# A change to a kernel

A Trainium2 kernel in Tile for eight cores. Each change is traced through the code before it is run; then its result is given, and at the end why.

## The inputs

From the reference program:

~~~python
D_MODEL = 2048
BATCH = 1
SEQ = 256
DEPTH = 1
RMS_EPS = 1e-6
ATTN_HEADS = 16
ATTN_HEAD_DIM = 128
Q_LORA = 512
KV_LORA = 256
IDX_HEADS = 16
IDX_DIM = 64
INDEX_TOPK = 256
Q_BLOCK = 128
SSM_EXPAND = 2
SSM_INNER = SSM_EXPAND * D_MODEL
SSM_HEAD_DIM = 64
SSM_HEADS = SSM_INNER // SSM_HEAD_DIM
SSM_GROUPS = 8
SSM_HEADS_PER_GROUP = SSM_HEADS // SSM_GROUPS
SSM_STATE = 128
SSM_CONV = 4
SSM_CONV_DIM = SSM_INNER + 2 * SSM_GROUPS * SSM_STATE
SSM_CHUNK = 256
PEER_HEADS = 8
PEER_NKEYS = 128
PEER_EXPERTS = PEER_NKEYS * PEER_NKEYS
PEER_KEY_DIM = 128
PEER_TOPK = 16
PEER_BLOCK = 128
IN_WIDTHS = (Q_LORA, KV_LORA, IDX_DIM, IDX_HEADS, SSM_INNER, SSM_CONV_DIM, SSM_HEADS, D_MODEL, D_MODEL)
IN_WIDTH = sum(IN_WIDTHS)
IN_OFFSETS = tuple(int(o) for o in np.cumsum(IN_WIDTHS)[:-1])
kernel_name = "hybrid_dsa_mamba2_peer_block"
~~~

The reference program's inputs, by name, type and shape, before any split over the cores:

~~~text
x: bfloat16 [1, 256, 2048]
g_norm1: bfloat16 [1, 2048]
w_in: bfloat16 [1, 2048, 15248]
g_cq: bfloat16 [1, 512]
g_ckv: bfloat16 [1, 256]
w_uq: bfloat16 [1, 512, 2048]
w_ukv: bfloat16 [1, 256, 4096]
g_qn: bfloat16 [1, 128]
g_kn: bfloat16 [1, 128]
w_iq: bfloat16 [1, 512, 1024]
w_o_attn: bfloat16 [1, 2048, 2048]
conv_w: bfloat16 [1, 4, 6144]
conv_b: bfloat16 [1, 6144]
dt_bias: bfloat16 [1, 64]
a_log: bfloat16 [1, 64]
d_skip: bfloat16 [1, 64]
g_ssm: bfloat16 [1, 4096]
w_o_ssm: bfloat16 [1, 4096, 2048]
w_out: bfloat16 [1, 2048, 2048]
g_norm2: bfloat16 [1, 2048]
w_peer_q: bfloat16 [1, 2048, 2048]
peer_keys: bfloat16 [1, 8, 2, 128, 128]
peer_u: bfloat16 [1, 16384, 2048]
peer_v: bfloat16 [1, 16384, 2048]
~~~

## The kernel

This version passes the check below. Parts that the changes do not touch are left out, as marked.

~~~python
import ml_dtypes
import numpy as np
from concourse import bass, mybir
BF = mybir.dt.bfloat16
F32 = mybir.dt.float32
U32 = mybir.dt.uint32
ALU = mybir.AluOpType
ACT = mybir.ActivationFunctionType
AX = mybir.AxisListType
G8 = [list(range(8))]
EIGHT = ("core_a", "core_b", "hbm")
EPS = 1e-6
NEG = -1.0e30
SENT = -3.0e38
KB = 1024
def input_shard_spec():
    col = (None, None, EIGHT)
    row = (None, EIGHT)
    return {
# ... lines 20 to 22 left out
        "dt_bias": row, "a_log": row, "d_skip": row, "g_ssm": row, "g_norm2": row,
    }
def _tables():
# ... lines 26 to 29 left out
        for tt in range(2):
# ... lines 31 to 39 left out
    fold = np.tile(np.eye(32, dtype=np.float32), (4, 1))
    hm = np.repeat(np.eye(4, dtype=np.float32), 32, axis=0)
    iota = np.tile(np.arange(128, dtype=np.float32), (128, 1))
    const = np.concatenate([ident, np.ones((128, 128), np.float32), fold, hm, iota], axis=1)
    tri = np.where(np.arange(128)[:, None] > np.arange(128)[None, :], NEG, 0.0).astype(np.float32)
    fold8 = np.tile(np.eye(16, dtype=np.float32), (8, 1))
# ... lines 46 to 49 left out
    constb = np.concatenate([ident, 0.5 * ident, tri, tri, fold8, selrow.reshape(128, 1024)], axis=1)
    return per_core, np.ascontiguousarray(const), constb.astype(ml_dtypes.bfloat16)
def kernel(tc, ins, outs):
    nc = tc.nc
    V, S, P, T, SY = nc.vector, nc.scalar, nc.gpsimd, nc.tensor, nc.sync
# ... lines 55 to 58 left out
    constb_d = nc.inline_tensor(constb_np, name="consttb")
    with tc.manual_schedule(engines={mybir.EngineType.PE, mybir.EngineType.DVE, mybir.EngineType.Activation, mybir.EngineType.Pool}), tc.sbuf_pool(name="small", bufs=1) as sm, tc.sbuf_pool(name="arena", bufs=1) as ar, \
            tc.psum_pool(name="pa", bufs=3) as ppa, tc.psum_pool(name="pf", bufs=5) as ppf:
        def at(shape, dtype, off, name, bufs=1):
            return ar.tile(shape, dtype, name=name, offset=off, bufs=bufs)
        def pa(shape, dtype=F32):
            return ppa.tile(shape, dtype, name="pa", tag="pa")
        def pf(shape, dtype=F32):
            return ppf.tile(shape, dtype, name="pf", tag="pf")
# ... lines 68 to 74 left out
        class Region:
            def __init__(self, lo, hi):
                self.cur, self.hi = lo, hi
            def __call__(self, shape, dtype, name, bufs=1):
# ... lines 79 to 81 left out
                assert self.cur <= self.hi, (name, self.cur, self.hi)
# ... lines 83 to 86 left out
        def ld(out, in_, depth=3, behind=None):
            i = SY.dma_start(out=out, in_=in_).ins
            if behind is not None:
                tc.add_manual_dep(i, behind.ins.name, SYNC, reason="behind a send")
            if chain:
                tc.add_manual_dep(i, chain[-1].name, ORDER, reason="load order")
            if len(chain) >= depth:
                tc.add_manual_dep(i, chain[-depth].name, SYNC, reason="load depth")
            chain.append(i)
            return i
        RA = Region(0, 64 * KB)
        RM = Region(152 * KB, 184 * KB)
        constb = sm.tile([128, constb_np.shape[1]], BF, name="constb")
        S.dma_start(out=constb[:, 0:256], in_=constb_d[:, 0:256])
        identb, identh = constb[:, 0:128], constb[:, 128:256]
        tri2 = constb[:, 256:512]
        fold8 = constb[:, 512:528]
        selrow = constb[:, 528:1552].rearrange("p (h m) -> p h m", h=8)
        xt = [at([128, 2048], BF, 128 * KB + tt * 4 * KB, f"xt{tt}") for tt in range(2)]
        x_d = ins["x"]
        w_in = ins["w_in"]
        for tt in range(2):
            ld(xt[tt][:], x_d[0, tt * 128:(tt + 1) * 128, :])
        vecs = sm.tile([46, 128], BF, name="vecs")
        S.dma_start(out=vecs[0:16, :], in_=ins["g_norm1"][0, :].rearrange("(k p) -> k p", p=128))
        wc = at([128, 16, 106], BF, 120 * KB, "wc")
        for q in range(2):
            ld(wc[:, 8 * q:8 * q + 8, :], w_in[0, 1024 * q:1024 * q + 1024, bass.ds(pid * 106, 106)].rearrange("(k p) c -> p k c", p=128))
# ... lines 115 to 120 left out
        def wslice(off, per, n):
            return w_in[0, :, bass.ds(pid * per + off, n)].rearrange("(k p) c -> p k c", p=128)
# ... lines 123 to 125 left out
        fold = const[:, 256:288]
        hm = const[:, 288:292]
        iota = const[:, 292:420]
        cw, cb = ins["conv_w"], ins["conv_b"]
        P.dma_start(out=vecs[36:40, :], in_=cw[0, :, bass.ds(pid * 128 + 4096, 128)])
        P.dma_start(out=vecs[40:41, :], in_=cb[0:1, bass.ds(pid * 128 + 4096, 128)])
        P.dma_start(out=vecs[41:45, :], in_=cw[0, :, bass.ds(pid * 128 + 5120, 128)])
        P.dma_start(out=vecs[45:46, :], in_=cb[0:1, bass.ds(pid * 128 + 5120, 128)])
# ... lines 134 to 136 left out
        P.dma_start(out=vecs[32:36, :], in_=cb[0, bass.ds(pid * 512, 512)].rearrange("(c p) -> c p", p=128))
        g2b = sm.tile([128, 2], BF, name="g2b")
        P.dma_start(out=g2b[:], in_=ins["g_norm2"][0, :].rearrange("(p z) -> p z", z=2))
        P.dma_start(out=const[:], in_=const_d[:])
        wdt = sm.tile([128, 16, 8], BF, name="wdt")
        ld(wdt[:], wslice(11088, 8, 8))
        hv = sm.tile([8, 2], BF, name="hv")
        SY.dma_start(out=hv[:, 0:1], in_=ins["dt_bias"][0, :].rearrange("(h o) -> h o", o=1))
        SY.dma_start(out=hv[:, 1:2], in_=ins["a_log"][0, :].rearrange("(h o) -> h o", o=1))
        wxs = [at([128, 16, 256], BF, 64 * KB + i * 8 * KB, f"wxs{i}") for i in range(2)]
        ld(wxs[0][:], wslice(4944, 512, 256))
        wbc = [at([128, 16, 128], BF, (80 + 4 * i) * KB, f"wbc{i}") for i in range(2)]
# ... lines 149 to 152 left out
        cins = [RM([128, 259], BF, f"cin{i}") for i in range(6)]
# ... lines 154 to 165 left out
        wiq = RA([128, 4, 1024], BF, "wiq")
        rowv = RA([128, 512 + 256 + 128 + 128 + 512 + 8], BF, "rowv")
# ... lines 168 to 171 left out
        dcm = RA([8, 4, 256], F32, "dcm")
        percore = sm.tile([128, per_core_np.shape[2]], F32, name="percore")
        ld(percore[:], per_core_d[bass.ds(pid, 1), :, :].rearrange("a p f -> (a p) f"))
        selx = percore[:, 0:256].rearrange("p (t m) -> p t m", t=2)
# ... lines 176 to 187 stand in the diff
        junk = at([128, 2048], BF, 88 * KB, "junk")
        junk2 = at([128, 2048], BF, 92 * KB, "junk2")
        ssq = sm.tile([128, 2], F32, name="ssq")
        xb = [pf([128, 4, 256], BF) for _ in range(4)]
        for tt in range(2):
            for k in range(16):
                T.transpose(xb[k // 4][:, k % 4, tt * 128:(tt + 1) * 128], xt[tt][:, k * 128:(k + 1) * 128], identb)
            if tt == 0:
                T.transpose(gps[:], vecs[0:16, :], identb[0:16, 0:16])
                g1T = sm.tile([128, 16], F32, name="g1T")
                V.tensor_copy(g1T[:], gps[:])
                S.activation(junk[:], xt[0][:], ACT.Square, accum_out=ssq[:, 0:1])
        def gmul(k):
            g = g1T[:, k].unsqueeze(2).to_broadcast([128, 8, 106])
            V.tensor_tensor(wgh[:, k], wc[:, k], g, ALU.mult)
            P.tensor_tensor(wgf[:, k], wc[:, k], g, ALU.mult)
        def hts(lo, hi):
            for k in range(lo, hi):
                V.tensor_scalar(hT[:, k, :], xT[:, k, :], g1T[:, k:k + 1], None, ALU.mult)
        ka, kb_ = slice(0, 8), slice(8, 16)
        def xcopy(q):
            (V.tensor_copy if q == 1 else S.copy)(xT[:, 4 * q:4 * q + 4, :], xb[q][:])
# ... lines 210 to 218 left out
        lat = [pa([128, 106]) for _ in range(2)]
        vps = pf([128, 46], BF)
        for i, (w, k0) in enumerate(((wgh, 0), (wgh, 8), (wgl, 0), (wgl, 8))):
            if i == 2:
                T.transpose(vps[:], vecs[:], identb[0:46, 0:46])
# ... lines 224 to 230 stand in the diff
            return 36 + j if i == 4 else 41 + j if i == 5 else (16 + 4 * j + i if j < 4 else 32 + i)
        def cdiags(*ii):
# ... lines 233 to 244 stand in the diff
                if eng is None:
                    V.tensor_scalar(diag[:, tt, :], ident, col2[:, tt:tt + 1], None, ALU.mult)
                else:
                    eng.activation(diag[:, tt, :], ident, ACT.Copy, scale=col2[:, tt:tt + 1])
            return diag
        def bcast_mm(diag):
            b = pa([128, 256])
# ... lines 252 to 271 stand in the diff
        ld(xown[:], x_d[0, :, bass.ds(pid * 256, 256)].rearrange("(t p) c -> p t c", p=128))
        wz = [at([128, 8, 512], BF, (88 + 8 * i) * KB, f"wz{i}") for i in range(2)]
        for i in range(4):
            ld(wz[i // 2][:, 4 * (i % 2):4 * (i % 2) + 4, :],
               w_in[0, 512 * i:512 * i + 512, bass.ds(pid * 512 + 848, 512)].rearrange("(k p) c -> p k c", p=128))
        wg = [at([128, 16, 256], BF, (104 + 8 * i) * KB, f"wgate{i}") for i in range(2)]
        for i in range(2):
            for q in range(2):
                ld(wg[i][:, 8 * q:8 * q + 8, :],
# ... lines 281 to 283 left out
        def uload(j, behind=None):
            un[j] = at([128, 4, 512], BF, int(nat[j] * KB), f"un{j}")
            for g in range(4):
                ld(un[j][32 * g:32 * g + 32], ins["peer_u"][0, j * 128:(j + 1) * 128, 512 * g:512 * g + 512].rearrange("(m k) d -> k m d", k=32),
                   depth=8, behind=behind)
        def utrans(*jj):
            for j in jj:
                uT[j] = at([128, 8, 128, 2], BF, int((nat[j - 1] if j else 28) * KB), f"uT{j}")
                src = un[j][:].rearrange("p m d -> p (m d)").bitcast(U32).rearrange("p (m h b i) -> p m b h i", m=4, h=2, b=8)
                dst = uT[j][:].rearrange("p b e z -> p (b e z)").bitcast(U32).rearrange("p (b m k) -> p m b k", b=8, m=4)
                for m in range(4):
                    V.transpose(dst[:, m], src[:, m])
        uload(0)
        uload(1)
# ... lines 298 to 306 stand in the diff
        def cin(i, b):
            V.tensor_tensor(cins[i][:, 3:259], b[:], rstb[:], ALU.mult)
        def conv(i):
# ... lines 310 to 320 stand in the diff
        cdiags(5)
        cin(0, p0)
        dtp = pf([128, 2, 8])
        dtk = sm.tile([128, 2, 8], F32, name="dtk")
# ... lines 325 to 330 stand in the diff
        rsc = sm.tile([128, 2, 2], F32, name="rsc")
        WG = Region(WG0, WG0 + 18 * KB)
        cqn = [WG([128, 512], F32, f"cqn{tt}") for tt in range(2)]
        cqs = [[WG([128, 512], BF, f"cqs{i}_{tt}") for tt in range(2)] for i in range(2)]
# ... lines 335 to 339 left out
        for tt in range(2):
            S.activation(cj[:], call[tt][:, 0:512], ACT.Square, accum_out=ssc[:, 0, tt:tt + 1], scale=512.0 ** -0.5)
        for tt in range(2):
            V.tensor_copy(kx2[tt][:], call[tt][:, 768:832].unsqueeze(1).to_broadcast([128, 2, 64]))
        V.tensor_scalar(rsc[:, 0], ssc[:, 0], EPS, None, ALU.add)
        P.tensor_tensor(rsc[:, 0], rsc[:, 0], mhalf[:, 0:2], ALU.pow)
        p1 = proj(1)
        dtt = pf([8, 256])
        for tt in range(2):
            T.transpose(dtt[:, tt * 128:(tt + 1) * 128], dtk[:, tt, :], ident)
        V.tensor_copy(dcm[:, 1, :], dtt[:])
        kxp = pa([128, 256])
        for tt in range(2):
            T.transpose(kxp[:, tt * 128:(tt + 1) * 128], kx2[tt][:].rearrange("p a c -> p (a c)"), ident)
        wb = pa([128, 16])
        for tt in range(2):
            T.matmul(wb[:], lhsT=selx[:, tt, :], rhs=call[tt][:, 832:848], start=(tt == 0), stop=(tt == 1))
        for tt in range(2):
            S.activation(cj[:, 0:256], call[tt][:, 512:768], ACT.Square, accum_out=ssc[:, 1, tt:tt + 1], scale=256.0 ** -0.5)
        for tt in range(2):
            V.scalar_tensor_tensor(cqn[tt][:], call[tt][:, 0:512], rsc[:, 0, tt:tt + 1], rv["g_cq"], ALU.mult, ALU.mult)
# ... lines 361 to 363 left out
        for tt in range(2):
            V.tensor_tensor(cqs[1][tt][:], cqn[tt][:], cqs[0][tt][:], ALU.subtract)
        p4 = proj(4)
        sb = pa([128, 2, 4, 32])
# ... lines 368 to 372 left out
        V.tensor_tensor(kxT[1][:], kxp[:], kxT[0][:], ALU.subtract)
        nat[6], nat[7] = wuqo, RA.cur / KB
        csT = [RA([128, 4, 32], BF, f"csT{i}") for i in range(2)]
        S.copy(csT[0][:], sb[:, 0])
# ... lines 377 to 383 stand in the diff
        wm = sm.tile([128, 2, 2, 4], F32, name="wm")
        for z in range(2):
            V.tensor_tensor(wm[:, z], wb[:].rearrange("p (g a z) -> p z g a", g=2, a=4)[:, z], hm.unsqueeze(1).to_broadcast([128, 2, 4]), ALU.mult)
        w4 = sm.tile([128, 4], F32, name="w4")
        V.tensor_reduce(w4[:], wm[:].rearrange("p z g a -> p (z g) a"), AX.X, ALU.add)
        qb = pa([128, 8, 32])
        for h in range(8):
            n = 0
            for i in range(2):
                for k in range(4):
                    T.matmul(qb[:, h, :], lhsT=wiq[:, k, h * 128:(h + 1) * 128], rhs=csT[i][:, k, :], start=(n == 0), stop=(n == 7))
                    n += 1
        V.tensor_scalar(rsc[:, 1], ssc[:, 1], EPS, None, ALU.add)
        P.tensor_tensor(rsc[:, 1], rsc[:, 1], mhalf[:, 0:2], ALU.pow)
# ... lines 398 to 435 stand in the diff
        V.scalar_tensor_tensor(work[:], nonc, NEG, scp[:], ALU.mult, ALU.add)
        m8 = sm.tile([32, 8], F32, name="m8")
        V.tensor_copy(dct[:], dps[:])
        cdiags(2, 3)
# ... lines 440 to 444 left out
                yield
        tk = topk()
        def step(n=1):
            for _ in range(n):
# ... lines 449 to 456 stand in the diff
        for hp in range(4):
            b = pf([128, 2, 256])
            for i in range(2):
                T.matmul(b[:, i, :], lhsT=selrow[0:72, 2 * hp + i, :], rhs=dch[0:72, :], start=True, stop=False)
                T.matmul(b[:, i, :], lhsT=identb, rhs=tri2, start=False, stop=True)
            if hp == 1:
                p2 = proj(2)
            V.tensor_copy(c0b[:, 2 * hp:2 * hp + 2], b[:, :, 127])
            V.tensor_tensor(dif[:, :, 2 * hp:2 * hp + 2, :].rearrange("p t h u -> p h t u"), b[:].rearrange("p h (t u) -> p h t u", t=2),
                            dct[:, :, 1, 2 * hp:2 * hp + 2].rearrange("p t h -> p h t").unsqueeze(3).to_broadcast([128, 2, 2, 128]), ALU.subtract)
            step()
            S.activation(dec[:, :, 2 * hp:2 * hp + 2, :], dif[:, :, 2 * hp:2 * hp + 2, :], ACT.Exp)
            if hp == 2:
                cin(2, p2)
        p3 = proj(3)
        cbp = pf([128, 3, 128])
        for i, (s, t) in enumerate(((0, 0), (1, 1), (0, 1))):
            T.matmul(cbp[:, i, :], lhsT=bct[:, 0, s * 128:(s + 1) * 128], rhs=bct[:, 1, t * 128:(t + 1) * 128], start=True, stop=True)
        cbs = RM([128, 3, 128], BF, "cbs")
        S.copy(cbs[:], cbp[:])
        ex = sm.tile([128, 2, 8], F32, name="ex")
# ... lines 478 to 488 stand in the diff
        for tt in range(2):
            b = pa([128, 2, 4, 128], BF)
            for i in range(2):
                for c in range(4):
                    T.transpose(b[:, i, c, :], cqs[i][tt][:, c * 128:(c + 1) * 128], identb)
            S.copy(cqT[0][:, :, tt * 128:(tt + 1) * 128], b[:, 0])
            V.tensor_copy(cqT[1][:, :, tt * 128:(tt + 1) * 128], b[:, 1])
        b = pa([128, 2, 256])
        for tt in range(2):
            for c in range(2):
# ... lines 499 to 507 stand in the diff
        step()
        ss8 = sm.tile([128, 2, 4], F32, name="ss8")
        qkn0 = RA.cur
        qkn = [RA([128, 4, 128], F32, f"qkn{tt}") for tt in range(2)]
        vv = RA([128, 2, 2, 128], BF, "vv")
        rs8 = sm.tile([128, 2, 4], F32, name="rs8")
        def qkv(tt):
            qp = pa([128, 2, 128])
# ... lines 516 to 520 left out
            kp = pf([128, 2, 2, 128])
# ... lines 522 to 527 left out
        def qkss(tt, qp, kp):
            for j in range(2):
                S.activation(cj[:, 0:128], qp[:, j, :], ACT.Square, accum_out=ss8[:, tt, j:j + 1], scale=128.0 ** -0.5)
            for j in range(2):
                S.activation(cj[:, 0:128], kp[:, j, 0, :], ACT.Square, accum_out=ss8[:, tt, 2 + j:3 + j], scale=128.0 ** -0.5)
            S.copy(vv[:, tt], kp[:, :, 1, :])
            V.tensor_scalar(rs8[:, tt, :], ss8[:, tt, :], EPS, None, ALU.add)
            P.tensor_tensor(rs8[:, tt, :], rs8[:, tt, :], mhalf[:, 0:4], ALU.pow)
        def qknorm(tt, qp, kp):
            for j in range(2):
                V.scalar_tensor_tensor(qkn[tt][:, j, :], qp[:, j, :], rs8[:, tt, j:j + 1], gq[:], ALU.mult, ALU.mult)
            for j in range(2):
                V.scalar_tensor_tensor(qkn[tt][:, 2 + j, :], kp[:, j, 0, :], rs8[:, tt, 2 + j:3 + j], rv["g_kn"], ALU.mult, ALU.mult)
# ... lines 541 to 543 left out
        V.tensor_tensor(wd[0][:], dec[:, 0], cbs[:, 0:1, :].to_broadcast([128, 8, 128]), ALU.mult)
        step()
        qk1 = qkv(1)
        V.tensor_tensor(wd[1][:], dec[:, 1], cbs[:, 1:2, :].to_broadcast([128, 8, 128]), ALU.mult)
# ... lines 548 to 556 left out
        for q in range(4):
            ld(wos[:, 8 * q:8 * q + 8, :], ins["w_o_ssm"][0, 1024 * q:1024 * q + 1024, :].rearrange("(k p) c -> p k c", p=128))
        z2 = [RM([128, 512], F32, f"z2_{tt}") for tt in range(2)]
        def zproj(tt, lo=0, hi=16, zp=None):
            if zp is None:
                zp = pf([128, 512])
            for k in range(lo, hi):
                T.matmul(zp[:], lhsT=hT[:, k, tt * 128:(tt + 1) * 128], rhs=wz[k // 8][:, k % 8, :], start=(k == 0), stop=(k == 15))
            return zp
        def zgate(tt, zp):
            S.activation(z2[tt][:], zp[:], ACT.Silu, scale=rst[:, tt:tt + 1])
        thg = at([128, 4, 256], F32, 60 * KB, "thg")
        def gate(i, lo=0, hi=16, b=None):
            if b is None:
                b = pf([128, 256])
            for k in range(lo, hi):
                T.matmul(b[:], lhsT=wg[i // 2][:, k, (i % 2) * 128:(i % 2 + 1) * 128], rhs=hT[:, k, :], start=(k == 0), stop=(k == 15))
            return b
        def gtanh(i, b):
            V.tensor_tensor(thg[:, i, :], b[:], rstb[:], ALU.mult)
            S.activation(thg[:, i, :], thg[:, i, :], ACT.Tanh, scale=0.5)
        qkT = [RA([128, 4, 256], BF, f"qkT{i}") for i in range(2)]
        assert RA.cur <= 60 * KB, RA.cur / KB
        def qkt(w):
            b = pa([128, 2, 256])
# ... lines 582 to 595 left out
        def yout(tt):
            yp = pf([128, 512])
# ... lines 598 to 601 left out
        def ysq(tt):
            S.activation(yj[:], y2[tt][:], ACT.Square, accum_out=ssy[:, tt:tt + 1])
        def ypow(tt):
            V.tensor_scalar(msy[:, tt:tt + 1], ssy[:, tt:tt + 1], 1.0 / 512, EPS, ALU.mult, ALU.add)
            P.tensor_tensor(rsy[:, tt:tt + 1], msy[:, tt:tt + 1], mhalf[:, 0:1], ALU.pow)
        def ynorm(tt):
            V.scalar_tensor_tensor(yns[tt][:], y2[tt][:], rsy[:, tt:tt + 1], rv["g_ssm"], ALU.mult, ALU.mult)
        def ytrans(tt):
            b = pf([128, 4, 128], BF)
# ... lines 611 to 617 left out
        def attout(tt):
            pT = at([128, 2, 2, 128], BF, WG0 + (8 + tt) * KB, f"pT{tt}")
            tb = pa([128, 2, 2, 128], BF)
# ... lines 621 to 625 left out
        def attout2(tt, pT):
            ob = pa([128, 2, 128])
# ... lines 628 to 633 left out
        utrans(0)
# ... lines 635 to 637 left out
        for st in range(2):
            xp = pf([128, 512], BF)
# ... lines 640 to 642 left out
        qknorm(1, *qk1)
        for st in range(2):
            V.tensor_tensor(xdt[st][:], xtok[st][:], dct[:, st, 0, :].unsqueeze(2).to_broadcast([128, 8, 64]), ALU.mult)
            P.tensor_tensor(xd[st][:], xtok[st][:], rv["d_skip"].unsqueeze(2).to_broadcast([128, 8, 64]), ALU.mult)
# ... lines 647 to 653 stand in the diff
        with tc.collective(replica_groups=G8, shared_outs=[aall[:], sall[:, :, 0], sall[:, :, 1]], sems=3, stream="m") as cc:
            def e3a():
                n = cc.remote_dma_broadcast_einops(aall[:], atT[:].rearrange("p j t -> p (j t)"), remote_sem=cc.sems[2], repeat="R p f -> S p R f")
                cc.wait_inc(cc.sems[2], n, acquire=[aall[:]])
            def e3(tt):
                n = cc.remote_dma_broadcast_einops(sall[:, :, tt].rearrange("p r c t -> p r (c t)"), ysT[tt][:].rearrange("p c t -> p (c t)"),
# ... lines 660 to 670 stand in the diff
                b = pa([128, 2, 256])
                for j in range(2):
                    for n, (a, kk) in enumerate(((0, 0), (1, 0), (0, 1))):
                        T.matmul(b[:, j, 0:sl], lhsT=qkT[a][:, j, tt * 128:(tt + 1) * 128], rhs=qkT[kk][:, 2 + j, 0:sl], start=(n == 0), stop=(n == 2))
                lgb.append(b)
            for tt in range(2):
                sl = 128 * (tt + 1)
                V.scalar_tensor_tensor(lg[tt][:, :, 0:sl], mall[:, tt:tt + 1, 0:sl].to_broadcast([128, 2, sl]), NEG, lgb[tt][:, :, 0:sl], ALU.mult, ALU.add)
                V.tensor_reduce(mx[tt][:, 0, :], lg[tt][:, :, 0:sl], AX.X, ALU.max, negate=True)
                for j in range(2):
                    S.activation(lg[tt][:, j, 0:sl], lg[tt][:, j, 0:sl], ACT.Exp, bias=mx[tt][:, 0, j:j + 1], accum_out=mx[tt][:, 1, j:j + 1])
# ... lines 682 to 685 left out
                    V.tensor_scalar(pb[tt][:, j, 0:sl], lg[tt][:, j, 0:sl], mx[tt][:, 2, j:j + 1], None, ALU.mult)
            yp0 = yout(0)
            yp1 = yout(1)
            op = pf([128, 8, 64])
# ... lines 690 to 703 stand in the diff
            V.tensor_tensor(y2[1][:], z2[1][:], yof, ALU.mult)
            g1 = gate(1, 0, 8)
            attout2(0, pT0)
            gate_a = attout2(1, pT1)
            gate(1, 8, 16, g1)
            e3a()
            ysq(1)
# ... lines 711 to 717 left out
            gate_e3 = ytrans(1)
            e3(1)
        gtanh(2, g2_)
        utrans(1)
        g3 = gate(3)
        gtanh(3, g3)
        utrans(2)
        xTown = sm.tile([128, 2, 2, 128], BF, name="xTown")
        xps = pf([128, 2, 2, 128], BF)
        for tt in range(2):
            xz = xown[:, tt, :].rearrange("p (c z) -> p z c", z=2)
# ... lines 729 to 739 stand in the diff
        xall = at([128, 2, 8, 2, 128], BF, 152 * KB, "xall")
        halves = [slice(128 * tt, 128 * tt + 128) for tt in range(2)]
        def oattn(tt):
            b = pf([128, 2, 128])
            for mc in range(2):
                for k in range(16):
                    T.matmul(b[:, mc, :], lhsT=woa[:, k, mc * 128:(mc + 1) * 128], rhs=aall[:, k // 2, (k % 2) * 256 + 128 * tt:(k % 2) * 256 + 128 * tt + 128], start=(k == 0), stop=(k == 15))
            tg = thg[:, 0:2, halves[tt]]
            V.scalar_tensor_tensor(tg, tg, 1.0, b[:], ALU.add, ALU.mult)
        def ossm(tt):
            b = pf([128, 2, 128])
# ... lines 751 to 754 left out
            V.scalar_tensor_tensor(tg, tg, 1.0, b[:], ALU.add, ALU.mult)
            return V.tensor_tensor(mix[tt][:], thg[:, 0:2, halves[tt]], tg, ALU.add)
# ... lines 757 to 764 left out
        def wo(tt):
            b = pf([128, 2, 128])
# ... lines 767 to 769 left out
            V.scalar_tensor_tensor(x1T[tt][:], b[:], 0.5, xTown[:, tt], ALU.mult, ALU.add)
            last = V.tensor_tensor(x1g[tt][:], x1T[tt][:], g2[:].unsqueeze(2).to_broadcast([128, 2, 128]), ALU.mult)
            S.activation(sq[tt][:], x1T[tt][:], ACT.Square)
            return last
        def wosum(tt):
            rb = pa([1, 128])
            for z in range(2):
                T.matmul(rb[:], lhsT=onesb[:], rhs=sq[tt][:, z, :], start=(z == 0), stop=(z == 1))
            S.copy(srow[tt][:], rb[:])
        with tc.collective(replica_groups=G8, shared_outs=[t[:] for t in mxall], sems=2, stream="x") as cc:
            def e4(tt):
# ... lines 781 to 796 stand in the diff
        qTt = [RQ([128, 2, 256], BF, f"qTt{i}") for i in range(2)]
        ms2 = sm.tile([128, 2], F32, name="ms2")
        rst2 = sm.tile([128, 2], F32, name="rst2")
        scs = [RQ([128, 2, 128], F32, f"sc{tt}") for tt in range(2)]
        def qproj(tt):
            b = pa([128, 2, 128])
# ... lines 803 to 808 left out
        def rms2(tt):
            rp = pa([128, 1])
            T.matmul(rp[:], lhsT=s8[tt][:], rhs=ones[0:8, 0:1], start=True, stop=True)
            V.tensor_scalar(ms2[:, tt:tt + 1], rp[:], 1.0 / 2048, EPS, ALU.mult, ALU.add)
            P.tensor_tensor(rst2[:, tt:tt + 1], ms2[:, tt:tt + 1], mhalf[:, 0:1], ALU.pow)
        def scores(tt):
            b = pa([128, 2, 128])
# ... lines 816 to 818 left out
            S.activation(scs[tt][:], b[:], ACT.Copy, scale=rst2[:, tt:tt + 1])
        with tc.collective(replica_groups=G8, shared_outs=[xall[:, tt] for tt in range(2)] + [t[:] for t in s8], sems=4, stream="y") as cc:
            def e5(tt):
                n = cc.remote_dma_broadcast_einops(xall[:, tt].rearrange("p b z t -> p b (z t)"), x1g[tt][:].rearrange("p z t -> p (z t)"), remote_sem=cc.sems[tt], repeat="R (b i) f -> S (R i) b f", sizes=dict(i=16))
                cc.wait_inc(cc.sems[tt], n, acquire=[xall[:, tt]])
            def s2(tt):
                n = cc.remote_dma_broadcast_einops(s8[tt][:], srow[tt][:], remote_sem=cc.sems[2 + tt], repeat="R p f -> S (R p) f")
# ... lines 826 to 832 stand in the diff
            for c in range(2):
# ... lines 834 to 849 stand in the diff
            vnat[j] = at([128, 2048], BF, vslot[j] * KB, f"vn{j}")
            ld(vnat[j][:], ins["peer_v"][0, j * 128:(j + 1) * 128, :], depth=2)
        acts = [at([128, 4, 256], BF, (12 + 2 * i) * KB, f"act{i}") for i in range(4)]
        uts = [RQ([128, 2, 256], F32, f"ut{i}") for i in range(2)]
        def unit(j, tt=None):
            if ub[j // 2] is None:
                ub[j // 2] = pf([128, 2, 256])
            b = ub[j // 2]
            o, r = (slice(0, 256), slice(0, 2)) if tt is None else (halves[tt], tt)
# ... lines 859 to 863 left out
        def unitdone(jp):
            rb = rstb2[:].unsqueeze(1).to_broadcast([128, 2, 256])
            if jp < 6:
                S.copy(uts[jp % 2][:], ub[jp][:])
                P.tensor_tensor(uts[jp % 2][:], uts[jp % 2][:], rb, ALU.mult)
            else:
                V.tensor_tensor(uts[jp % 2][:], ub[jp][:], rb, ALU.mult)
            if 0 < jp < 7:
                unitact(jp - 1)
            if jp >= 6:
                unitact(jp)
# ... lines 875 to 878 left out
        def route(tt):
# ... lines 880 to 895 left out
            V.tensor_tensor(cand[:], s16[:, 0, :].unsqueeze(2).to_broadcast([128, 16, 16]),
                            s16[:, 1:2, :].to_broadcast([128, 16, 16]), ALU.add)
# ... lines 898 to 916 left out
            S.activation(tp[:], tp[:], ACT.Exp, bias=ng[:, 0:1], accum_out=ng[:, 1:2])
# ... lines 918 to 925 left out
            for c in cc2:
                V.tensor_tensor(eqs[c][:], hlf[:, c, :].unsqueeze(2).to_broadcast([128, 16, 16]),
                                iota[:, 0:16].unsqueeze(1).to_broadcast([128, 16, 16]), ALU.is_equal)
            yield
            for c in cc2:
                V.tensor_tensor(eqs[c][:], eqs[c][:], i16f[:, c:c + 1, :].to_broadcast([128, 16, 16]), ALU.mult)
            yield
            for c in cc2:
                V.tensor_reduce(res[tt][:, 1 + c, :], eqs[c][:], AX.X, ALU.add)
# ... lines 935 to 937 left out
        def sendroute(tt):
            b = pa([16, 3, 128])
# ... lines 940 to 947 left out
        V.tensor_copy(iob[:], iota.unsqueeze(2).to_broadcast([128, 128, 2]))
        a16b = sm.tile([128, 16, 2], BF, name="a16b")
        V.tensor_copy(a16b[:], a16.unsqueeze(2).to_broadcast([128, 16, 2]))
# ... lines 951 to 955 left out
        def onehot_a(tt):
            tv = tvs(tt)
            V.tensor_tensor(aoh[tt][:], tv[1].unsqueeze(2).to_broadcast([128, 64, 16, 2]),
                            a16b[:].unsqueeze(1).to_broadcast([128, 64, 16, 2]), ALU.is_equal)
            (P if tt == 0 else V).tensor_tensor(aoh[tt][:], aoh[tt][:], tv[0].unsqueeze(2).to_broadcast([128, 64, 16, 2]), ALU.mult)
            gs[tt] = at([128, 16, 128], BF, (28, 168)[tt] * KB, f"gs{tt}")
        def onehot_b(tt, gi, eng=None, slot=None):
            boh = at([128, 8, 128, 2], BF, (slot or (160, 164, 120, 124)[gi % 4]) * KB, f"boh{tt}_{gi}")
            (eng or V).tensor_tensor(boh[:], tvs(tt)[2][:, 8 * gi:8 * gi + 8, :].unsqueeze(2).to_broadcast([128, 8, 128, 2]),
                                     iob[:].unsqueeze(1).to_broadcast([128, 8, 128, 2]), ALU.is_equal)
            return boh
        def gates16(tt, gi, boh):
            if gi % 2 == 0:
                gb[0] = pa([128, 32, 16])
# ... lines 970 to 974 left out
        def finish_gates(tt, lo=0, hi=4):
            for i in range(lo, hi):
                V.tensor_tensor(gs[tt][:, 4 * i:4 * i + 4, :], gs[tt][:, 4 * i:4 * i + 4, :], acts[i][:, :, tt * 128:(tt + 1) * 128], ALU.mult)
        def rsteps(g, n):
            for _ in range(n):
                next(g, None)
        r0, r1 = route(0), route(1)
        unit(0, 0)
        scores(0)
        rsteps(r0, 5)
# ... lines 985 to 988 left out
        rsteps(r0, 1)
        unit(0, 1)
        scores(1)
        dg = bcast_diag(rst2, S)
        rsteps(r0, 20)
        unit(1, 1)
        unit(2, 1)
        unit(3)
# ... lines 997 to 1019 stand in the diff
        bo[0] = onehot_b(0, 0)
        utrans(12)
        bo[1] = onehot_b(0, 1)
# ... lines 1023 to 1025 left out
        utrans(13)
        unit(11)
        unitdone(4)
        gates16(0, 1, bo[1])
        bo[3] = onehot_b(0, 3)
        utrans(14)
        unit(12)
        gates16(0, 2, bo[2])
        unitdone(5)
        bo[4] = onehot_b(0, 4)
        bo[5] = onehot_b(0, 5)
        utrans(15)
# ... lines 1038 to 1043 left out
        unitdone(6)
# ... lines 1045 to 1049 left out
        unitdone(7)
        finish_gates(0, 3, 4)
        onehot_a(1)
        x1p = pa([128, 2, 256])
# ... lines 1054 to 1058 left out
        x1o = [at([16, 8, 256], F32, (144 + 8 * tt) * KB, f"x1o{tt}") for tt in range(2)]
        with tc.collective(replica_groups=G8, shared_outs=[t[:] for t in x1o], sems=1, stream="r") as cc:
            n = 0
            for tt in range(2):
                n += cc.remote_dma_broadcast_einops(x1o[tt][:], x1k[:, tt, :], remote_sem=cc.sems[0], rearrange="R (S p) f -> S p R f")
            cc.wait_inc(cc.sems[0], n, acquire=[t[:] for t in x1o])
        out = outs[0]
        RF = Region(88 * KB, 120 * KB)
        parts = ((0, 0, 2048), (1, 0, 1024), (1, 1024, 512), (1, 1536, 256), (1, 1792, 256))
        ysn = [RF([128, n], BF, f"ysn{i}") for i, (_, _, n) in enumerate(parts)]
        yrv = [RF([128, n], BF, f"yrv{i}") for i, (_, _, n) in enumerate(parts)]
        fall = [RF([128, n], BF, f"fall{i}") for i, (_, _, n) in enumerate(parts)]
        fin = [RF([16, n], BF, f"fin{i}") for i, (_, _, n) in enumerate(parts)]
        def vchunk(i, q, mids=()):
            tt, d0, n = parts[i]
            w = min(n, 512)
            b = pf([128, w])
            mids = dict(mids)
            for j in range(16):
                if j in mids:
                    mids[j]()
# ... lines 1080 to 1092 stand in the diff
                if gi + 4 < 8:
                    bohs[gi + 4] = onehot_b(1, gi + 4)
            return go
        bohs = {gi: onehot_b(1, gi) for gi in range(4)}
        with tc.collective(replica_groups=G8, shared_outs=[t[:] for t in yrv + fall], sems=10, stream="v") as cc:
            def a2a(i):
                n = cc.remote_dma_broadcast_einops(yrv[i][:], ysn[i][:], remote_sem=cc.sems[i], rearrange="R (S p) f -> S (R p) f")
                cc.wait_inc(cc.sems[i], n, acquire=[yrv[i][:]])
            def gat(i):
# ... lines 1102 to 1129 stand in the diff
~~~

## The check

Each version is built for the chip and then run in the instruction-level simulator with its race detector on. The run must end, and the outputs must be finite and agree with the reference within bounds. A version can fail by a data race, a semaphore race, a deadlock, NaN or inf, wrong values, a read of memory that it has not written, or a refusal by the build. The simulator fills memory that was never written with NaN and refuses most reads of bytes that still belong to an earlier tile. Tile gives a tile its slot at its first write; tiles of one tag take their slots in the order in which the code first writes them, while other ready work may be reordered; a deadlock over slots is found when the kernel is built.

## Change 1, to the kernel above

~~~diff
--- before.py
+++ after.py
@@ -176,12 +176,14 @@
         a16 = percore[:, 256:272]
         nonc = percore[0:32, 272:528]
         rv = {}
-        o = 0
-        for nm, n in (("g_cq", 512), ("g_ckv", 256), ("g_qn", 128), ("g_kn", 128), ("g_ssm", 512), ("d_skip", 8)):
-            ld(rowv[:, o:o + n], ins[nm][0:1, :].to_broadcast([128, n]), depth=4)
+        def ldrow(nm, n):
+            o = rowo[0]
+            rowo[0] += n
+            ld(rowv[:, o:o + n], ins[nm][0:1, :].to_broadcast([128, n]), depth=6)
             rv[nm] = rowv[:, o:o + n]
-            o += n
-        ld(wbc[0][:], wslice(9040, 128, 128))
+        rowo = [0]
+        ldrow("g_cq", 512)
+        ldrow("g_ckv", 256)
         xT = at([128, 16, 256], BF, 136 * KB, "xT")
         hT = at([128, 16, 256], BF, 144 * KB, "hT")
         gps = pa([128, 16], BF)
@@ -224,7 +226,6 @@
             for tt in range(2):
                 for k in range(k0, k0 + 8):
                     T.matmul(lat[tt][:], lhsT=xT[:, k, tt * 128:(tt + 1) * 128], rhs=w[:, k, :], start=(i == 0 and k == 0), stop=(i == 3 and k == 15))
-        hts(0, 3)
         vT = sm.tile([128, 46], F32, name="vT")
         V.tensor_copy(vT[:], vps[:])
         def ccol(i, j):
@@ -233,12 +234,14 @@
             for i in ii:
                 for j in range(4):
                     S.activation(cdiag[:, i, j, :], identb, ACT.Identity, scale=vT[:, ccol(i, j):ccol(i, j) + 1])
-        cdiags(0, 1, 4)
         ms = sm.tile([128, 2], F32, name="ms")
         V.tensor_scalar(ms[:], ssq[:], 1.0 / 2048, EPS, ALU.mult, ALU.add)
         rst = sm.tile([128, 2], F32, name="rst")
         P.tensor_tensor(rst[:], ms[:], mhalf[:, 0:2], ALU.pow)
-        hts(3, 8)
+        hts(0, 4)
+        for k in range(10, 16):
+            S.activation(hT[:, k, :], xT[:, k, :], ACT.Copy, scale=g1T[:, k:k + 1])
+        cdiags(0, 1, 4)
         def bcast_diag(col2, eng=None):
             diag = sm.tile([128, 2, 128], F32, name="diag")
             for tt in range(2):
@@ -252,20 +255,19 @@
             for tt in range(2):
                 T.matmul(b[:, tt * 128:(tt + 1) * 128], lhsT=ones, rhs=diag[:, tt, :], start=True, stop=True)
             return b
-        dg = bcast_diag(rst)
-        hts(8, 10)
         for tt in range(2):
             gate_e1 = V.tensor_scalar(cm[tt][:], lat[tt][:], rst[:, tt:tt + 1], None, ALU.mult)
         allgather([(call[tt][:].rearrange("p (r c) -> p r c", r=8), cm[tt][:]) for tt in range(2)])
-        rbp = bcast_mm(dg)
-        rstb = sm.tile([128, 256], F32, name="rstb")
-        hts(10, 16)
-        V.tensor_copy(rstb[:], rbp[:])
+        dg = bcast_diag(rst)
+        hts(4, 10)
+        ld(wbc[0][:], wslice(9040, 128, 128), behind=gate_e1)
+        for nm, n in (("g_qn", 128), ("g_kn", 128), ("g_ssm", 512), ("d_skip", 8)):
+            ldrow(nm, n)
         for q in range(2):
-            ld(wiq[:, 2 * q:2 * q + 2, :], ins["w_iq"][0, 256 * q:256 * q + 256, :].rearrange("(k p) c -> p k c", p=128), behind=gate_e1 if q == 0 else None)
-        ld(constb[:, 256:1552], constb_d[:, 256:1552])
+            ld(wiq[:, 2 * q:2 * q + 2, :], ins["w_iq"][0, 256 * q:256 * q + 256, :].rearrange("(k p) c -> p k c", p=128))
         ld(wbc[1][:], wslice(9040 + 1024, 128, 128))
         ld(wxs[1][:], wslice(4944 + 256, 512, 256))
+        ld(constb[:, 256:1552], constb_d[:, 256:1552])
         ld(wuq[:], ins["w_uq"][0].rearrange("(k p) c -> p k c", p=128))
         ld(wukv[:], ins["w_ukv"][0].rearrange("(k p) c -> p k c", p=128))
         xown = RM([128, 2, 256], BF, "xown")
@@ -298,9 +300,10 @@
         woa = at([128, 16, 256], BF, 80 * KB, "woa")
         for q in range(2):
             ld(woa[:, 8 * q:8 * q + 8, :], ins["w_o_attn"][0, 1024 * q:1024 * q + 1024, :].rearrange("(k p) c -> p k c", p=128), depth=5)
-        def proj(i):
-            b = pf([128, 256])
-            for k in range(16):
+        def proj(i, lo=0, hi=16, b=None):
+            if b is None:
+                b = pf([128, 256])
+            for k in range(lo, hi):
                 lw = wbc[i - 4][:, k, :] if i >= 4 else wxs[i // 2][:, k, (i % 2) * 128:(i % 2 + 1) * 128]
                 T.matmul(b[:], lhsT=lw, rhs=hT[:, k, :], start=(k == 0), stop=(k == 15))
             return b
@@ -310,11 +313,16 @@
             c = pf([128, 256])
             for j in range(4):
                 T.matmul(c[:], lhsT=cdiag[:, i, j, :], rhs=cins[i][:, j:j + 256], start=(j == 0), stop=(j == 3))
+            return c
+        def silu(i, c):
             cc = ccol(i, 4)
             S.activation(bct[:, i - 4, :] if i >= 4 else xsT[:, i, :], c[:], ACT.Silu, bias=vT[:, cc:cc + 1])
         def table(func):
             S.activation(warm[:], onesb[:], func)
         p0 = proj(0)
+        rbp = bcast_mm(dg)
+        rstb = sm.tile([128, 256], F32, name="rstb")
+        V.tensor_copy(rstb[:], rbp[:])
         hvf = sm.tile([8, 4], F32, name="hvf")
         V.tensor_copy(hvf[:, 0:2], hv[:])
         S.activation(hvf[:, 2:3], hvf[:, 1:2], ACT.Exp)
@@ -325,6 +333,7 @@
         for tt in range(2):
             for k in range(16):
                 T.matmul(dtp[:, tt, :], lhsT=hT[:, k, tt * 128:(tt + 1) * 128], rhs=wdt[:, k, :], start=(k == 0), stop=(k == 15))
+        for tt in range(2):
             V.tensor_scalar(dtk[:, tt, :], dtp[:, tt, :], rst[:, tt:tt + 1], None, ALU.mult)
         ssc = sm.tile([128, 2, 2], F32, name="ssc")
         cj = RA([128, 512], BF, "cj")
@@ -377,7 +386,6 @@
         V.tensor_copy(csT[1][:], sb[:, 1])
         S.activation(dcm[:, 2, :], dcm[:, 1, :], ACT.Abs, bias=hvf[:, 0:1])
         S.activation(dcm[:, 2, :], dcm[:, 2, :], ACT.Exp, scale=-1.0)
-        table(ACT.Silu)
         cin(1, p1)
         V.tensor_scalar(dcm[:, 3, :], dcm[:, 1, :], hvf[:, 0:1], 0.0, ALU.add, ALU.max)
         cin(4, p4)
@@ -398,38 +406,47 @@
         qiT = [RA([128, 8, 32], BF, f"qiT{i}") for i in range(2)]
         S.copy(qiT[0][:], qb[:])
         V.tensor_tensor(qiT[1][:], qb[:], qiT[0][:], ALU.subtract)
-        conv(0)
+        S.activation(dcm[:, 2, :], dcm[:, 2, :], ACT.Ln, bias=1.0)
+        table(ACT.Silu)
+        c0 = conv(0)
+        silu(0, c0)
         rls = [RA([128, 256], F32, f"rl{i}") for i in range(2)] + [at([128, 256], F32, (128 + i) * KB, f"rl{2 + i}") for i in range(2)]
-        scp = pa([32, 256])
         def ilogits(i):
             z, g = i // 2, i % 2
             b = pa([128, 256])
             for n, (a, kk) in enumerate(((0, 0), (1, 0), (0, 1))):
                 T.matmul(b[:], lhsT=qiT[a][64 * z:64 * z + 64, 4 * g:4 * g + 4, :].rearrange("p h q -> p (h q)"), rhs=kxT[kk][64 * z:64 * z + 64, :], start=(n == 0), stop=(n == 2))
             V.tensor_scalar(rls[i][:], b[:], 0.0, w4[:, i:i + 1], ALU.max, ALU.mult)
-        for i in range(4):
-            ilogits(i)
-        P.tensor_tensor(rls[0][:], rls[0][:], rls[1][:], ALU.add)
-        V.tensor_tensor(rls[2][:], rls[2][:], rls[3][:], ALU.add)
-        V.tensor_tensor(rls[0][:], rls[0][:], rls[2][:], ALU.add)
-        conv(1)
-        S.activation(dcm[:, 2, :], dcm[:, 2, :], ACT.Ln, bias=1.0)
-        table(ACT.Silu)
+        p5 = proj(5, 0, 8)
+        ilogits(0)
+        ilogits(1)
         V.tensor_tensor(dcm[:, 0, :], dcm[:, 2, :], dcm[:, 3, :], ALU.add)
         V.tensor_scalar(dcm[:, 2, :], dcm[:, 0, :], hvf[:, 2:3], -1.0, ALU.mult, ALU.mult)
         V.memset(dcm[:, 3, :], 1.0)
+        P.tensor_tensor(rls[0][:], rls[0][:], rls[1][:], ALU.add)
+        proj(5, 8, 16, p5)
+        ilogits(2)
+        ilogits(3)
+        V.tensor_tensor(rls[2][:], rls[2][:], rls[3][:], ALU.add)
         V.tensor_tensor_scan(dcm[:, 1, :], dcm[:, 3, :], dcm[:, 2, :], 0.0, ALU.mult, ALU.add)
-        T.matmul(scp[:], lhsT=fold, rhs=rls[0][:], start=True, stop=True)
+        V.tensor_tensor(rls[0][:], rls[0][:], rls[2][:], ALU.add)
+        c1 = conv(1)
+        silu(1, c1)
+        cin(5, p5)
         V.tensor_copy(dch[0:8, :], dcm[:, 1, :])
         V.tensor_tensor(dcm[:, 2, :], dcm[:, 1, :], dch[0:8, :], ALU.subtract)
-        p5 = proj(5)
+        c4 = conv(4)
+        silu(4, c4)
+        scp = pa([32, 256])
+        T.matmul(scp[:], lhsT=fold, rhs=rls[0][:], start=True, stop=True)
         dps = pf([128, 2, 2, 8])
         for tt in range(2):
             for w in range(2):
                 T.transpose(dps[:, tt, w, :], dcm[:, w, tt * 128:(tt + 1) * 128], ident[0:8, 0:8])
         dct = sm.tile([128, 2, 2, 8], F32, name="dct")
-        conv(4)
-        cin(5, p5)
+        c5 = conv(5)
+        silu(5, c5)
+        table(ACT.Exp)
         V.tensor_copy(dch[32:40, :], dcm[:, 2, :])
         V.tensor_tensor(dch[64:72, :], dcm[:, 2, :], dch[32:40, :], ALU.subtract)
         work = RA([32, 256], F32, "work")
@@ -449,8 +466,6 @@
                 next(tk, None)
         step()
         step()
-        conv(5)
-        table(ACT.Exp)
         c0b = sm.tile([128, 8], F32, name="c0b")
         dif = at([128, 2, 8, 128], F32, 128 * KB, "dif")
         dec = at([128, 2, 8, 128], BF, 136 * KB, "dec")
@@ -478,11 +493,10 @@
         V.tensor_tensor(ex[:, 0, :], c0b[:], dct[:, 0, 1, :], ALU.subtract)
         V.tensor_tensor(ex[:, 1, :], dct[:, 1, 1, :], c0b[:], ALU.subtract)
         S.activation(ex[:], ex[:], ACT.Exp)
-        table(ACT.Silu)
         step()
         for tt in range(2):
             V.scalar_tensor_tensor(ckn[tt][:], call[tt][:, 512:768], rsc[:, 1, tt:tt + 1], rv["g_ckv"], ALU.mult, ALU.mult)
-        conv(2)
+        c2 = conv(2)
         step()
         cin(3, p3)
         step()
@@ -499,9 +513,12 @@
                 T.transpose(b[:, c, tt * 128:(tt + 1) * 128], ckn[tt][:, c * 128:(c + 1) * 128], ident)
         S.copy(ckT[0][:], b[:])
         V.tensor_tensor(ckT[1][:], b[:], ckT[0][:], ALU.subtract)
+        table(ACT.Silu)
+        silu(2, c2)
         step()
         step()
-        conv(3)
+        c3 = conv(3)
+        silu(3, c3)
         gq = sm.tile([128, 128], F32, name="gq")
         V.tensor_scalar(gq[:], rv["g_qn"], 128.0 ** -0.5, None, ALU.mult)
         V.tensor_tensor(ex[:, 0, :], ex[:, 0, :], dct[:, 0, 0, :], ALU.mult)
@@ -647,7 +664,7 @@
         V.tensor_tensor(xdt[2][:], xtok[0][:], ex[:, 0, :].unsqueeze(2).to_broadcast([128, 8, 64]), ALU.mult)
         keys = sm.tile([128, 2, 128], BF, name="keys")
         ld(keys[:], ins["peer_keys"][0, 0].rearrange("c k d -> k c d"))
-        for j in range(2, 7):
+        for j in (2, 3):
             uload(j)
         aall = at([128, 8, 512], BF, WG0, "aall")
         sall = at([128, 8, 2, 4, 128], BF, 12 * KB, "sall")
@@ -660,11 +677,12 @@
                                                    remote_sem=cc.sems[tt], repeat="R p f -> S p R f")
                 cc.wait_inc(cc.sems[tt], n, acquire=[sall[:, :, tt]])
             zgate(0, zp0)
-            table(ACT.Exp)
             zp1 = zproj(1, 0, 8)
             qkt(0)
             qkt(1)
             zproj(1, 8, 16, zp1)
+            zgate(1, zp1)
+            table(ACT.Exp)
             lgb = []
             for tt in range(2):
                 sl = 128 * (tt + 1)
@@ -690,14 +708,13 @@
             T.matmul(op[:].rearrange("p h e -> p (h e)"), lhsT=cbs[:, 2, :], rhs=xdt[2][:].rearrange("p h e -> p (h e)"), start=True, stop=True)
             probs(0)
             V.tensor_tensor(y2[0][:], z2[0][:], yp0[:], ALU.mult)
+            ysq(0)
             probs(1)
-            zgate(1, zp1)
             g0 = gate(0)
             yo = at([128, 8, 64], F32, dcmo, "yo")
             yof = yo[:].rearrange("p h e -> p (h e)")
             V.tensor_tensor(yo[:], op[:], ex[:, 1, :].unsqueeze(2).to_broadcast([128, 8, 64]), ALU.mult)
             pT0, pT1 = attout(0), attout(1)
-            ysq(0)
             ypow(0)
             V.tensor_tensor(yof, yof, yp1[:], ALU.add)
             ynorm(0)
@@ -729,11 +746,11 @@
             for z in range(2):
                 T.transpose(xps[:, tt, z, :], xz[:, z, :], identb)
         S.copy(xTown[:], xps[:])
-        uload(7, behind=gate_e3)
+        uload(4, behind=gate_e3)
         wout = at([128, 16, 256], BF, 176 * KB, "wout")
         for q in range(2):
             ld(wout[:, 8 * q:8 * q + 8, :], ins["w_out"][0, 1024 * q:1024 * q + 1024, :].rearrange("(k p) c -> p k c", p=128), depth=8)
-        uload(8)
+        uload(5)
         RX = Region(8 * KB, 12 * KB)
         RS = Region(84 * KB, 86 * KB)
         mxall = [at([128, 8, 2, 128], BF, (160 + 4 * tt) * KB, f"mxall{tt}") for tt in range(2)]
@@ -781,16 +798,16 @@
                 n = cc.remote_dma_broadcast_einops(mxall[tt][:].rearrange("p r m t -> p r (m t)"), mix[tt][:].rearrange("p m t -> p (m t)"), remote_sem=cc.sems[tt], repeat="R p f -> S p R f")
                 cc.wait_inc(cc.sems[tt], n, acquire=[mxall[tt][:]])
             oattn(0)
-            utrans(3, 4)
+            utrans(3)
             gate_e4 = ossm(0)
             e4(0)
             wpq = at([128, 16, 256], BF, 168 * KB, "wpq")
             wpqv = ins["w_peer_q"][0].rearrange("(r b i z) c -> r i b (z c)", r=8, b=8, i=16)
             for r in range(8):
                 ld(wpq[16 * r:16 * r + 16].rearrange("p (b z) c -> p b (z c)", z=2), wpqv[r], depth=8, behind=gate_e4)
+            utrans(4)
+            oattn(1)
             utrans(5)
-            oattn(1)
-            utrans(6, 7)
             gate_e4 = ossm(1)
             e4(1)
         RQ = Region(20 * KB, 28 * KB)
@@ -826,7 +843,7 @@
                 cc.wait_inc(cc.sems[2 + tt], n, acquire=[s8[tt][:]])
             gate_e5 = wo(0)
             e5(0)
-            uload(9, behind=gate_e5)
+            uload(6, behind=gate_e5)
             wosum(0)
             s2(0)
             kb = pf([128, 2, 128], BF)
@@ -834,16 +851,15 @@
                 T.transpose(kb[:, c, :], keys[:, c, :], identb)
             keysT = sm.tile([128, 2, 128], BF, name="keysT")
             S.copy(keysT[:], kb[:])
-            utrans(8)
             gate_e5 = wo(1)
             e5(1)
+            utrans(6)
             qproj(0)
             wosum(1)
             s2(1)
-            for j in range(10, 16):
+            for j in range(7, 16):
                 uload(j, behind=gate_e5)
         rms2(0)
-        utrans(9)
         vnat = [None] * 16
         vslot = [52, 56, 80, 64, 68, 72, 76, 0, 4, 60, 8, 32, 36, 40, 44, 48]
         for j in range(16):
@@ -997,23 +1013,24 @@
         rbp = bcast_mm(dg)
         rstb2 = sm.tile([128, 256], F32, name="rstb2")
         S.copy(rstb2[:], rbp[:])
-        rsteps(r1, 4)
+        utrans(7)
+        rsteps(r1, 5)
         unit(4)
         sendroute(0)
         unitdone(0)
-        rsteps(r1, 4)
+        utrans(8)
         unit(5)
         unitdone(1)
-        rsteps(r1, 6)
+        utrans(9)
+        rsteps(r1, 20)
         onehot_a(0)
         unit(6)
         unit(7)
         unitdone(2)
         utrans(10)
-        rsteps(r1, 20)
         unit(8)
+        unitdone(3)
         utrans(11)
-        unitdone(3)
         unit(9)
         sendroute(1)
         bo = [None] * 8
@@ -1080,13 +1097,14 @@
                 T.matmul(b[:], lhsT=gs[tt][:, j, :], rhs=vnat[j][:, d0 + q * w:d0 + q * w + w], start=(j == 0), stop=(j == 15))
             S.copy(ysn[i][:, q * w:q * w + w // 2], b[:, 0:w // 2])
             V.tensor_copy(ysn[i][:, q * w + w // 2:q * w + w], b[:, w // 2:w])
-        def reduce(i):
+        def reduce(i, q):
             tt, d0, n = parts[i]
             w = min(n, 512)
-            for q in range(0, n, w):
-                fb = pa([16, w])
-                T.matmul(fb[:], lhsT=fold8, rhs=yrv[i][:, q:q + w], start=True, stop=True)
-                V.tensor_tensor(fin[i][:, q:q + w], fb[:], x1o[tt][:].rearrange("p r f -> p (r f)")[:, d0 + q:d0 + q + w], ALU.add)
+            fb = pa([16, w])
+            T.matmul(fb[:], lhsT=fold8, rhs=yrv[i][:, q * w:q * w + w], start=True, stop=True)
+            V.tensor_tensor(fin[i][:, q * w:q * w + w], fb[:], x1o[tt][:].rearrange("p r f -> p (r f)")[:, d0 + q * w:d0 + q * w + w], ALU.add)
+        def red(i, q):
+            return lambda: reduce(i, q)
         def g1m(gi):
             def go():
                 gates16(1, gi, bohs[gi])
@@ -1102,28 +1120,25 @@
                 n = cc.remote_dma_broadcast_einops(fall[i][:], fin[i][:], remote_sem=cc.sems[5 + i], repeat="R p f -> S (R p) f")
                 cc.wait_inc(cc.sems[5 + i], n, acquire=[fall[i][:]])
             vchunk(0, 0)
-            vchunk(0, 1, ((1, g1m(0)), (5, g1m(1)), (9, g1m(2)), (13, g1m(3))))
-            vchunk(0, 2, ((0, g1m(4)), (4, g1m(5)), (8, g1m(6)), (12, g1m(7))))
+            vchunk(0, 1, ((4, g1m(0)), (8, g1m(1)), (12, g1m(2))))
+            vchunk(0, 2, ((0, g1m(3)), (3, g1m(4)), (6, g1m(5)), (9, g1m(6)), (12, g1m(7))))
             finish_gates(1)
             vchunk(0, 3)
             a2a(0)
             vchunk(1, 0)
-            reduce(0)
+            vchunk(1, 1, tuple((4 * q, red(0, q)) for q in range(4)))
             gat(0)
-            vchunk(1, 1)
             a2a(1)
             vchunk(2, 0)
             a2a(2)
-            reduce(1)
+            vchunk(3, 0, ((0, red(1, 0)), (8, red(1, 1))))
             gat(1)
-            vchunk(3, 0)
             a2a(3)
-            reduce(2)
+            vchunk(4, 0, ((4, red(2, 0)),))
             gat(2)
-            vchunk(4, 0)
             a2a(4)
             for i in (3, 4):
-                reduce(i)
+                reduce(i, 0)
                 gat(i)
         for i, (tt, d0, n) in enumerate(parts):
             SY.dma_start(out=out[0, tt * 128:(tt + 1) * 128, d0:d0 + n], in_=fall[i][:])
~~~

### Trace

1. Hunks in order.
- Row vectors: `ldrow` with counter `rowo` replaces the loop. Two rows load early, four later, depth 6, and `wbc[0]` moves later.
- `hT`: `hts(0, 3)` is removed. `hts(0, 4)`, ACT for k 10..15 and `hts(4, 10)` fill it, and `cdiags(0, 1, 4)` moves after the ACT writes.
- `allgather` precedes `bcast_diag`. `bcast_mm(dg)` and `rstb` move after `p0`.
- Load order: `wbc[0]` and four rows behind `gate_e1`, and `constb[:, 256:1552]` after `wxs[1]`.
- `proj` becomes splittable. `conv` returns its PSUM tile and `silu` reads it.
- Middle: Ln moves earlier, `p5` is split around `ilogits`, and `scp` (tag pa) moves later.
- `c2` stays open until `silu(2)`, and `c3` follows.
- Collective "m": `zgate(1, zp1)` and `ysq(0)` move earlier.
- U weights: loads 4, 5, 6 and 7.. move later. `utrans` 7, 8 and 9 move past the `vnat` loads.
- `r1` stepping becomes 5 then 20.
- Tail: `reduce(i, q)` runs per 512 columns inside `vchunk`, and gate products move to other trips.

2. Row vectors. Is every name written before use? `rowo = [0]` precedes both early calls. Offsets run 0, 512, 768, 896, 1024, 1536, ending at 1544, the width of `rowv`. `d_skip` and `g_ssm` are first read far below the second loop. Closed.

3. `hT`. Does any k stay unwritten? DVE writes 0..3, then 4..9. ACT writes 10, 11, .., 15 with `scale=g1T[:, k:k + 1]`, a [128,1] SBUF operand, which the Trainium skill's ScalarE page allows. Sixteen slices in all, each once. `proj(0)` on PE waits for both writers through the tile dependencies.

4. `rstb`. PE order is now `p0`, then the two matmuls of `rbp`. DVE order is `cm`, the two diag slices, `hts(4, 10)`, then the `rstb` copy. `p0` needs `hT` and `wxs[0]`, loaded earlier, and `dg` is already issued on DVE. The first reader is `cin(0, p0)`, below the copy. `rbp` takes one of three pa slots; `gps` and both `lat` tiles have their readers before it. No wait points forwards.

5. Loads. `gate_e1` exists before `behind=gate_e1`. It depends on `lat` and `rst`, that is on `wc`, `vecs` and `xt`, all loaded earlier in the code, so the SYNC edge closes no cycle. `constb` from 256 on is read by `selrow`, `tri2` and `fold8`, after the projection that needs `wbc[1]`. `woa` at 80 KB covers both `wbc` tiles and waits for `proj(5)`. The loads printed before that point cover what `proj(5)` uses. Closed.

6. pf tiles, five slots. `p0` and `dtp` are read promptly. `p1` and `p4` are open together and freed by `cin(1, p1)` and `cin(4, p4)`. Then `c0` is freed by `silu(0, c0)`. `p5` opens, `c1` opens and closes, `cin(5, p5)` frees `p5`, and `c4` opens and closes. `dps` and `c5` are open together, two. In the hp loop come four `b` tiles and `p2`, then `p3`, `cbp` and `c2`. `c2` stays open across `cin(3, p3)` and pa transposes only, until `silu(2, c2)`. At most about four are open, and each reader on DVE or ACT depends only on earlier PE work.

7. pa tiles, three slots. `kxp`, `wb`, `sb`, then `qb` as fourth: `kxp` was consumed by both `kxT` writes. Then `ilogits` 0..3 take one tile each, freed by its DVE op. `scp` is still first written after them.

8. Does splitting `p5` break its accumulation? `proj(5, 0, 8)` starts at k=0, and k=8..15 carry `start=False` into the same tile. In between PE writes only pa tiles. The PSUM page says a `first_mm` clears bits in its own 2 KiB bank, and two live tiles never share a bank. The sum survives.

9. Scan chain. `dcm[:, 2]` goes Abs, Exp, Ln on ACT in order. DVE then adds `dcm[:, 3]`, which was written by the max line, and sets it to 1.0 only afterwards. The scan reads both after those writes. `scp` reads `rls[0]` after Pool's add and the last DVE add. Values are unchanged.

10. Collective "m". `zp1` is finished by `zproj(1, 8, 16, zp1)` before `zgate(1, zp1)`. `ysq(0)` follows the `y2[0]` product. PSUM pressure drops.

11. U weights. `utrans(j)` writes at `nat[j - 1]`, so `un[j - 1]` must be finished. The order 3, 4, 5, 6, 7, 8, 9, 10 is kept. `unit(7)` follows `utrans(7)`, `unit(8)` follows `utrans(8)`, `unit(9)` follows `utrans(9)`. The gates `gate_e3` and `gate_e5` rest on work needing none of the U tiles loaded behind them.

12. Can the `vnat` loads take a slot that `uT[7]` or `uT[8]` needs? `nat[6]` and `nat[7]` lie in RA. `un[6]` coexisted with `sall` at 12 to 28 KB in the passing code, so they lie in the part of RA that vslots 32 to 56 cover. The `vnat` loop now precedes `utrans(7)` and `utrans(8)` in the code. If a `vnat` tile there were written first, `uT[8]` would wait for `vchunk`, which PE reaches after `unit(8)`: a cycle.

13. Against that: slots are given at the first write. The loads are one ordered chain, and vslots 32..48 stand last, at indices 11 to 15, after 0 and 4. If those earlier slots hold `uT` tiles read by `unit(4)` or `unit(5)`, the chain cannot reach index 11 before `utrans(8)`, which stands before `unit(5)`. The other entries of `nat` are left out, so this stays open in principle; no printed line shows the cycle.

14. Routing. `r1` gets 5 + 20 steps before `sendroute(1)`, where it had 34. The yield count is partly unseen; `r0` also ends on a 20 used to exhaust it, and `next(g, None)` tolerates excess. Likely complete.

15. pf in the unit phase. `ub[0]` and `ub[1]` are open, `ub[2]` opens at `unit(4)`, and `unitdone(0)` and `unitdone(1)` free two. `ub[3]` opens at `unit(6)`, `unitdone(2)` frees one, and `ub[4]` opens before `unitdone(3)`. At most three.

16. Tail. Part 0 has n=2048, w=512: `red(0, q)` at j = 0, 4, 8, 12 covers columns 0, 512, 1024, 1536. Part 1 has two pieces, at j = 0 and 8. Part 2 has one, at j = 4. Parts 3 and 4 call `reduce(i, 0)` with w=256. Every `gat(i)` follows all pieces of `fin[i]`, and each `red` follows its `a2a`. No `a2a(i)` depends on a later gather, so cores do not wait in a ring. `sems[i]` and `sems[5 + i]` stay one per transfer.

17. Gate products. gi = 0, 1, 2 run at j = 4, 8, 12, and gi = 3..7 at j = 0, 3, 6, 9, 12. `bohs[gi + 4]` is made by `g1m(gi)`, so `bohs[4]` exists before `g1m(4)`. `finish_gates(1)` follows all eight.

18. Weighing. Steps 2 to 11 and 14 to 17 yield no fault. The riskiest new access is the write of `uT[8]` into `nat[7]` after the `vnat` loop. Its protection is the chain order with `vslot = [52, 56, 80, ...]` putting 32..48 last, which the printed lines support without proving. A pass is forecast; a slot deadlock at build is the main alternative.

Verdict before the run: it passes the check (chance of passing: 66 in 100).

### Result

The version deadlocked.

~~~text
concourse.bass_interp.DeadlockException: Deadlock detected!
Tile uT7_1999 (needed by I-2000, InstStreamTranspose from kernel.py::297) is waiting for a slot of tag 'offset=37408 bytes=4096 bufs=1 align_bytes=32' of pool 'arena' (bufs=1); live tiles on the bytes of that tag's free slots: vn12_1762, vn13_1764.
Tile vn14_1766 (needed by I-1767, InstDMACopy from kernel.py::88) is waiting for a slot of tag 'offset=45056 bytes=4096 bufs=1 align_bytes=32' of pool 'arena' (bufs=1); live tiles on the bytes of that tag's free slots: un7_1689.
If tiles on the same bytes must be live at the same time, give one of them other bytes, for example with offset= or a larger ring window.
Core 0, ins I-1769, InstDMACopy from kernel.py::88 deadlocked waiting for instruction I-1767, InstDMACopy from kernel.py::88 to start in instruction I-1769
Core 0, ins I-2001, InstStreamTranspose from kernel.py::297 deadlocked waiting for instruction I-2000, InstStreamTranspose from kernel.py::297 to start in instruction I-2001
Core 0, ins I-2002, InstStreamTranspose from kernel.py::297 deadlocked waiting for instruction I-2001, InstStreamTranspose from kernel.py::297 to start in instruction I-2002
Core 0, ins I-2006, InstMax from kernel.py::901 deadlocked waiting for instruction I-2003, InstStreamTranspose from kernel.py::297 to start in instruction I-2006
Core 0, ins I-2007, InstMax from kernel.py::901 deadlocked waiting for instruction I-2006, InstMax from kernel.py::901 to start in instruction I-2007
Core 0, ins I-2008, InstMaxIndex from kernel.py::904 deadlocked waiting for instruction I-2006, InstMax from kernel.py::901 to complete in instruction I-2008
Core 0, ins I-2008, InstMaxIndex from kernel.py::904 deadlocked waiting for instruction I-2007, InstMax from kernel.py::901 to start in instruction I-2008
Core 0, ins I-2009, InstMaxIndex from kernel.py::904 deadlocked waiting for instruction I
~~~

## Trying a fix

Step 12 raised this kind of cycle: `uT7` (37408 to 41504) waits for `vn12` and `vn13` (36864 to 45056), whose last use is in `vchunk`. `vn14` waits for `un7`, which `utrans(7)` reads. First writes follow program order, so the `vnat` loop must stand below `utrans(7)`, `utrans(8)` and `utrans(9)`.

~~~diff
--- before.py
+++ after.py
@@ -861,9 +861,4 @@
                 uload(j, behind=gate_e5)
         rms2(0)
-        vnat = [None] * 16
-        vslot = [52, 56, 80, 64, 68, 72, 76, 0, 4, 60, 8, 32, 36, 40, 44, 48]
-        for j in range(16):
-            vnat[j] = at([128, 2048], BF, vslot[j] * KB, f"vn{j}")
-            ld(vnat[j][:], ins["peer_v"][0, j * 128:(j + 1) * 128, :], depth=2)
         acts = [at([128, 4, 256], BF, (12 + 2 * i) * KB, f"act{i}") for i in range(4)]
         uts = [RQ([128, 2, 256], F32, f"ut{i}") for i in range(2)]
@@ -1023,4 +1018,9 @@
         unitdone(1)
         utrans(9)
+        vnat = [None] * 16
+        vslot = [52, 56, 80, 64, 68, 72, 76, 0, 4, 60, 8, 32, 36, 40, 44, 48]
+        for j in range(16):
+            vnat[j] = at([128, 2048], BF, vslot[j] * KB, f"vn{j}")
+            ld(vnat[j][:], ins["peer_v"][0, j * 128:(j + 1) * 128, :], depth=2)
         rsteps(r1, 20)
         onehot_a(0)
~~~

The passing order returns: `utrans(7)`, `utrans(8)`, `utrans(9)`, then the `vnat` loads, then `utrans(10)`, while the transposes stay late as the change wants. All U loads precede `vn12` in the chain, so the message shows that they had their slots. The other tiles crossed by the move also lay between the loads and `vchunk` in the passing version, so overlap is unlikely. The 25 steps of `r1` before `sendroute(1)` and the reordered tail remain the main risk. Chance of passing: 80 in 100.

The patched version passed the check.

The run confirms that the cycle is gone and that no other fault shows in the check; the version was not run on a chip. The message shows only `vn12`, `vn13` and `vn14` on the bytes in question; whether `vn0` to `vn11` had to move rests on entries of `nat` in left-out lines. The "must stand below" of the try is not shown for `utrans(9)` either: `nat[8]` stands in left-out lines. Neither the 25 steps nor the tail was tested alone.

## Why change 1 failed

The deciding rule is Tile's, from its source: overlapping tiles placed by offset are first written in program order, each after the last use of the earlier ones on its bytes. In the passing kernel `utrans(6, 7)` and `utrans(8)` stood above the V loads, so the V tiles waited for the units. Change 1 reversed that order: `vn12` and `vn13` took the bytes, `uT[7]` had to wait for `vchunk`, and PE cannot reach `vchunk` before `unit(7)`, which needs `uT[7]`.

On a chip. The build stops while the instructions are being ordered, so no program exists and nothing reaches a chip.

The trace in hindsight. Step 12 raised the right hazard but followed only `uT[8]` and `unit(8)`; `uT[7]` is caught first. Step 13 then let it go with "the chain cannot reach index 11 before `utrans(8)`", on the unchecked assumption that slots 0 and 4 hold `uT` tiles still waiting for `unit(4)` or `unit(5)`. A late position in `vslot` orders the V loads among themselves. Against the U tiles the place of the whole loop in the code decides, and it stood above `utrans(7)`, so even a late `vn12` is written before `uT[7]`. Step 18 repeated the chain order as protection.

The printed code showed the danger: `nat[6], nat[7] = wuqo, RA.cur / KB` read as RA bytes, and `assert RA.cur <= 60 * KB` bounds them. The line that sets `wuqo` is left out; the message puts `uT7` there, at 37408. With 12 to 28 KB in `sall` and 28 to 32 KB in `uT0`, the rest of RA up to 60 KB is entirely covered by `vslot` entries. The old order wrote `uT[7]`, `uT[8]` and `uT[9]` before the loop, and the diff removed that order; the patched version restores it. A 66 per cent pass was too high with that question open.

To carry over. When a change moves a tile's first write past loads to overlapping arena bytes, the code order gives those loads the bytes first: check whether their last reader waits for the moved tile, and if it does, keep the loads below that write or give one of the tiles other bytes. Order within the load chain is no protection.
